# A change to a kernel

A Trainium2 kernel in raw Bass. Each change is traced through the code before it is run; then its result is given, and at the end why.

## The inputs

From the reference program:

~~~python
D_MODEL = 1024
BATCH = 1
SEQ = 512
DEPTH = 2
CHUNK = 64
N_B_LAYERS = DEPTH // 2
N_A_LAYERS = DEPTH - N_B_LAYERS
SSM_EXPAND = 2
SSM_D_INNER = SSM_EXPAND * D_MODEL
SSM_HEAD_DIM = 64
SSM_HEADS = SSM_D_INNER // SSM_HEAD_DIM
SSM_GROUPS = 8
SSM_HEADS_PER_GROUP = SSM_HEADS // SSM_GROUPS
SSM_STATE = 128
SSM_CONV = 4
SSM_CONV_DIM = SSM_D_INNER + 2 * SSM_GROUPS * SSM_STATE
SSM_IN_DIM = 2 * SSM_D_INNER + 2 * SSM_GROUPS * SSM_STATE + SSM_HEADS
SSD_CHUNK = CHUNK
DT_MIN = 0.001
DT_MAX = 0.1
DIFF_HEAD_DIM = 64
DIFF_V_DIM = 2 * DIFF_HEAD_DIM
DIFF_HEADS = D_MODEL // DIFF_V_DIM
DIFF_WIDTH = DIFF_HEADS * DIFF_V_DIM
KV_DIM = DIFF_HEADS * 2 * DIFF_HEAD_DIM + DIFF_WIDTH
Q_BLOCK = 128
ALIBI_MAX_EXP = 8.0
EPS = 1e-5
DEPTH_2 = 1
N_META = 16
D_MIX = D_MODEL
D_POOL = D_MIX // 4
POOL_WINDOWS = (2, 4, 8, 16)
POOL_GROUPS = len(POOL_WINDOWS)
POOL_GW = D_POOL // POOL_GROUPS
D_CONV = D_MIX // 4
CONV_K = 31
D_RNN = D_MIX - D_POOL - D_CONV
RG_HEADS = 8
def setup_inputs(seed=0):
    out = dict(first_inputs(seed))
    for name, value in second_inputs(seed + 1).items():
        if name != "x":
            out[name + "_2"] = value
    return out
def setup_inputs(seed=0):
    import zlib
    import numpy as np
    out = dict(_drawn_inputs(seed))
    spreads = {}
    factors = {'a_conv_b': 4.003,
     'kv_norm_g': 2.69,
     'b_norm_g': 2.713,
     'b_sub_g': 3.797,
     'convb_dw_b_2': 5.932,
     'convb_ln_g_2': 3.73,
     'convb_ln_b_2': 8.0,
     'rg_b_a_2': 62.382,
     'rg_b_x_2': 36.152}
    for name, (base, spread) in spreads.items():
        noise = np.random.default_rng([zlib.crc32(name.encode()), seed]).standard_normal(out[name].shape)
        drawn = base * np.exp(spread * noise) if base else spread * noise
        out[name] = __import__('jax').numpy.asarray(drawn.astype(out[name].dtype))
    for name, factor in factors.items():
        out[name] = (out[name] * factor).astype(out[name].dtype)
    return out
~~~

## The kernel

This version passes the check below. Parts that the changes do not touch are left out, as marked.

~~~python
import math
from contextlib import ExitStack
import concourse.bass as bass
from concourse import mybir
ALU = mybir.AluOpType
ACT = mybir.ActivationFunctionType
AX = mybir.AxisListType
F32 = mybir.dt.float32
F32R = mybir.dt.float32r
P = 128
D = 1024
KT = D // P
# ... lines 13 to 32 left out
U_OUT2 = U_IN2 + 14
U_MLP = U_OUT2 + 8
# ... lines 35 to 79 left out
class Lin:
    def __init__(self, c, k=0, reg=None):
        self.c, self.k, self.reg = c, k, reg
    def __add__(self, n):
        return Lin(self.c + n, self.k, self.reg)
    def __sub__(self, n):
        return self + (-n)
    def __mul__(self, n):
        return Lin(self.c * n, self.k * n, self.reg)
    @property
    def half(self):
        assert self.k % 2 == 0
        return Lin(self.c // 2, self.k // 2, self.reg)
    @property
    def par(self):
        assert self.k % 2 == 0
        return self.c % 2
    @property
    def v(self):
        return self.c if self.reg is None or self.k == 0 else self.reg * self.k + self.c
class Steps:
    def __init__(self, eng, sem):
        self.eng, self.sem, self.base, self.n = eng, sem, Lin(0), 0
    def __call__(self, ins):
        ins.then_inc(self.sem, 1)
        self.n += 1
    def wait(self):
        self.eng.wait_ge(self.sem, (self.base + self.n).v)
    def upto(self, n):
        self.eng.wait_ge(self.sem, (self.base + n).v)
# ... lines 110 to 122 left out
def build(nc, t):
    with ExitStack() as ctx:
        def sb(name, shape, dt=F32):
            return ctx.enter_context(nc.sbuf_tensor(name, shape, dt))
        w_raw = sb("w_raw", [P, 2, KT, P])
# ... lines 128 to 135 left out
        par = sb("par", [P, NPAR])
# ... lines 137 to 151 left out
        arena = sb("arena", [P, ARENA])
# ... lines 153 to 197 left out
        asc = place(2 * P * 10, at=0)
        awt = place(10, P)
        aq = place(2, SEQ, at=KT * T2)
        ak = place(2, SEQ)
        asg = place(2, SEQ)
        avt = place(NT, 2 * P)
        aon = place(SEQ)
        aog = place(SEQ)
        afm2 = place(SEQ)
        dist = place(SEQ)
        lamt = place(4 * 64)
        lamp = place(2, 64)
        mg = place(KT, META)
        sqm = place(KT, META)
        bdw = mixw[:, 0:10 * P].rearrange("p (a b) -> p a b", a=10)
        pwt = mixw[:, 10 * P:14 * P].rearrange("p (a b c) -> p a b c", a=2, b=2)
        rr = place(T2, at=0)
        cu = place(2, DW_K - 1 + T2)
        pls = place(2, POOL_PAD + T2)
        bvt, bgt = pls[:, 0, 0:T2], pls[:, 1, 0:T2]
        dwo = place(2, SEQ)
        cxp = place(POOL_PAD + T2)
        xc = place(4, T2)
        cg = place(4, T2)
        plp = place(2, POOL_PAD + T2)
        pool_sums = ((pls[:, 0, :], pls[:, 1, :]), (cu[:, 0, 0:POOL_PAD + T2], cu[:, 1, 0:POOL_PAD + T2]))
        rtmp = place(8, T2)
        yf = [cu[:, 0, 0:SEQ], cu[:, 1, 0:SEQ], rtmp[:, 0, 0:SEQ], rtmp[:, 4, 0:SEQ]]
        lnt = dwo.rearrange("p a b -> p (a b)").rearrange("p (a b) -> p a b", a=NT)
        def over(name, at, words, dt=F32R, base=None):
            return nc.alloc_sbuf_tensor_at(name, [P, words], dt, offset=(arena_at if base is None else base) + 4 * at)
        def blocks_of(v):
            return v.rearrange("p (k m) -> p k m", m=P)
        sum_pr = arena[:, 0:1024].rearrange("p (k a m) -> p k a m", k=4, a=2)
        sum_q = blocks_of(arena[:, 1024:1536])
        sum_u = blocks_of(mixw[:, 1024:1536])
        keep_m5 = arena[:, 1536:1792]
        keep_u2 = mixw[:, 1536:1792]
        fts = [arena[:, 1792 + 1024 * i:2816 + 1024 * i].rearrange("p (a b) -> p a b", a=2) for i in range(2)]
        pair_raw = (arena[:, 9984:12032].rearrange("p (k a m) -> p k a m", k=KT, a=2),
                    w_raw.rearrange("p u k m -> p (u k m)").rearrange("p (k a m) -> p k a m", k=KT, a=2))
        inv_row = arena[:, 14080:14080 + P]
        res_scaled = arena[:, 0:4 * P].rearrange("p (k m) -> p k m", k=4)
        t_f32 = [fts[1].rearrange("p a (c b) -> p (a c) b", c=2)] + [
            arena[:, at:at + 1024].rearrange("p (k b) -> p k b", k=4) for at in (0, 8960, 8960)]
        def of_four(v):
            return v.rearrange("p (k b) -> p k b", k=4)
        t_hi = [a_hi[:, 0:4, 256:512]] + [of_four(over(f"t{i}_hi", 3840 + 2048 * (i - 2), 1024)[:, :]) for i in (2, 3, 4)]
        t_lo = [a_lo[:, 0:4, 256:512]] + [of_four(over(f"t{i}_lo", 4864 + 2048 * (i - 2), 1024)[:, :]) for i in (2, 3, 4)]
        def slots(a, q, w):
            a = a[:, :].rearrange("p (h k m) -> p h k m", h=2, k=4)
            return {"A": a, "Q": blocks_of(q[:, :]),
                    "PR": w[:, 1, :, :].rearrange("p (k a) m -> p k a m", a=2),
                    "U": w[:, 0, 0:4, :], "D": w[:, 0, 4:8, :]}
        s_hi = slots(over("pair_hi", 12032, 1024), over("q_hi", 0, 512, base=mixw_at), w_hi)
        s_lo = slots(over("pair_lo", 13056, 1024), over("q_lo", 512, 512, base=mixw_at), w_lo)
        top[0] = 6 * T2 + 2 * SEQ
        osb = place(NT, D)
        gout = place(D)
        scratch = place(NT, SEQ)
        S = {}
        for name in (
            "anorm_in par_in con_in tab_in x_in0 x_in1 x_in2 x_in3 meta_in lam_in dist_in bd_in pw_in raw0 raw1 ab_in acs_out gout_in out0 out1 "
            "hi_ready lo_ready unit_done acc_read part_done "
            "act_own dve_own pool_own seg_ready relu_done "
            "consts_set warm_set x_tp x_hi x_lo x_cpv x_cpa dtw_ready xsum_ready xsd_ready rs_ready rb_ready rt_ready "
            "dt_done dt_pre dt_x dt_row dt_exp dt_tok dt_acs dt_tp tok_ready gt_ready tap_ready "
            "pre_silu silu_done mexp_ready dec_ready e_ready tpx_ready cb_ready bt_ready xw_ready m_ready "
            "st_ready s_ready y_ready u_ready gsq_ready gadd_ready gst_ready gsr_ready gsd_ready grs_ready grb_ready un_ready uh_ready "
            "ul_ready "
            "sq_ready ss_ready nst_ready ah_ready al_ready nsd_ready nrs_ready nrb_ready nrt_ready bh_ready bl_ready "
            "sc_ready scs_ready mx_ready ex_ready w_ready wt_tp wt_ready v_half sg_ready o_ready osd_ready "
            "on_ready ont_ready og_ready oh_ready ol_ready "
            "meta_sq s2_ready r1_ready rr_ready "
            "bg_ready tap0_ready dw_ready ln_tp ln_sd ln_shift ln_ready lnb_tp cs_ready pwm_ready xc0_ready "
            "sp_done tanh_done ln_stat xc_ready rg_ready rga_ready at_ready m2_ready mu_ready scan_ready ge_ready yc_ready "
            "pool_ready poolm_ready yf_ready yh_ready yl_ready half_hi half_lo "
            "lam_sum lam_exp sp_pre sp_exp "
            "ft_ready fh_ready fl_ready left_add left_sq left_ready right_add right_done osum_ready ors_ready left_done left_end out_done").split():
            S[name] = ctx.enter_context(nc.semaphore(name))
        for name, before in (("w_raw0", "x_in0"), ("w_raw1", "x_in1"), ("w_sum", "xw_ready"), ("w_hi", "mexp_ready"),
                             ("w_lo", "bt_ready"), ("w_pe", "tpx_ready"), ("w_kept", "dec_ready"), ("w_relu", "gsd_ready"),
                             ("w_added", "s_ready"), ("t_sum", "u_ready"), ("t_hi", "gsr_ready"), ("half_read", "st_ready"),
                             ("res_ready", "un_ready")):
            S[name] = S[before]
        block = ctx.enter_context(nc.Block())
        def bank(i):
            return psum[:, i, :]
        def acc(m):
            return psum[:, m.par, :]
        def acc2(m):
            return psum[:, 2 * m.par:2 * m.par + 2, 0:HALF2]
        def wide_block(w, u):
            return w[:, u.par, :, :].rearrange("p (k a) m -> p k (a m)", k=2)
        def first_values(m):
            return m.reg is None and m.c == M_ATT + 1
        def value_bank(m, half):
            return bank(2) if half and first_values(m) else acc(m + half)
        def value_block(w, u):
            return w[:, u.par, :, :].rearrange("p (k a) m -> p k (a m)", k=4)
        def halves(v):
            return v.rearrange("p (a b) -> p a b", a=2)
        def stat_at(c, n=NT, rows=P):
            return stat[0:rows, c:c + n]
        pe_count, raw_count = {}, {}
        for half in range(2):
            for i in range(PAIRS[half]):
                q = PAIR0[half] + i
                raw_count[q] = 1 + sum(raw_count.get((j, i % 2), 0) for j in range(q))
                raw_count[q, i % 2] = 1
                if i:
                    for name, p in (("M1", q), ("M4", q - 1), ("M6", q), ("M2", q), ("M5", q), ("M7", q), ("M3", q)):
                        pe_count[name, p] = len(pe_count) + 1
                else:
                    for name in ("M1", "M5", "M6", "M2", "M7", "M3"):
                        pe_count[name, q] = len(pe_count) + 1
            pe_count["M4", q] = len(pe_count) + 1
        LO_ORDER = ("Q", "A", "PR", "U", "D")
        def on_pe(name, q):
            return S["w_pe"], USED + pe_count[name, q]
        def on_raw(q):
            return S[f"w_raw{(q - PAIR0[q >= PAIR0[1]]) % 2}"], 16 + 16 * raw_count[q]
        def on_sum(name, q):
            return S["w_sum"], USED + 3 * q + 1 + ("PR", "Q", "U").index(name)
        def on_hi(name, q):
            return S["w_hi"], USED + 5 * q + 1 + LO_ORDER.index(name)
        def on_lo(name, q):
            return S["w_lo"], USED + 5 * q + 1 + LO_ORDER.index(name)
        def on_kept(name, q):
            return S["w_kept"], USED + 3 * q + 1 + ("M1", "U2", "M5").index(name)
        def on_relu(name, q):
            return S["w_relu"], USED + 2 * q + 1 + ("C11", "C21").index(name)
        def on_added(name, q):
            return S["w_added"], USED + 2 * q + 1 + ("C22", "C12").index(name)
        def raw_of(q):
            return pair_raw[(q - PAIR0[q >= PAIR0[1]]) % 2].rearrange("p (h k) a m -> p h k a m", h=2)
        X_SUM, X_SD, X_RS = 0, 4, 8
        G_SD, G_RS, DEC = 12, 16, 20
        G_SUM = X_SUM
        A_MX, A_NB, A_SUM, A_RC = 28, 36, 44, 52
        O_SUM, O_SD, O_RS = 60, 64, 68
        O_LEFT, O_BIAS = G_SD, G_RS
        LAM, SLOPE, EA, LAMS = 72, 73, 74, 94
        N_SD, N_RS, N_R2 = 76, 82, 88
        O_INV = 94
        @block.sync
        def _(sp):
            def load(u, w, k0, col):
                if u.reg is not None or u.c >= 2:
                    sp.wait_ge(S["lo_ready"], (u - 1).v)
                src = w.rearrange("(k p) m -> p k m", p=P)[:, k0:k0 + KT, ds(col.v, P)]
                sp.dma_start(w_raw[:, u.par, :, :], src).then_inc(S[f"raw{u.par}"], 16)
            def group(g, j0=0):
                for j, c in list(enumerate(ssd_cols(g)))[j0:]:
                    load(g * 6 + (U_MAMBA + j), t["a_w_in"], 0, c)
            sp.dma_start(ident, t["consts"][:, K_ID:K_ID + P]).then_inc(S["con_in"], 16)
            for i in range(4):
                if i == 1:
                    load(Lin(U_MAMBA), t["a_w_in"], 0, ssd_cols(Lin(0))[0])
                if i == 3:
                    sp.dma_start(wdt, t["w_dt"]).then_inc(S["raw0"], 16)
                sp.dma_start(x_tok[:, :, 256 * i:256 * i + 256], t["x"].rearrange("(t p) d -> p t d", p=P)
                             [:, :, 256 * i:256 * i + 256]).then_inc(S[f"x_in{i}"], 16)
            group(Lin(0), 1)
            group(Lin(1))
            with sp.Fori(0, 3) as i:
                group(Lin(2, 2, i))
                group(Lin(3, 2, i))
            for k in range(2):
                for m in range(4):
                    load(Lin(U_WOUT + 4 * k + m), t["a_w_out"], k * KT, Lin(m * P))
            with sp.Fori(0, 2) as i:
                for k in range(2):
                    for m in range(2):
                        load(Lin(U_WOUT + 8 + 2 * k + m, 4, i), t["a_w_out"], k * KT, Lin(4 + m, 2, i) * P)
            def head(n):
                u = n * 4 + U_ATT
                k, q, v = head_slots(n)
                load(u + k, t["w_kv"], 0, n * P)
                for j in (q, *v) if q < v[0] else (*v, q):
                    if j == q:
                        load(u + q, t["b_w_in"], 0, n * P)
                    elif odd_head(n):
                        load(u + j, t["b_w_in"], 0, (n + (j - 3)) * P + D)
                    else:
                        load_values(u + j, j - v[0], n * P + D)
            def load_values(u, part, col):
                sp.wait_ge(S["lo_ready"], (u - 1).v)
                src = t["w_kv"].rearrange("(k p) m -> p k m", p=P)[:, 4 * part:4 * part + 4, ds(col.v, 2 * P)]
                sp.dma_start(value_block(w_raw, u), src).then_inc(S[f"raw{u.par}"], 16)
            head(Lin(0))
            head(Lin(1))
            with sp.Fori(0, 3) as i:
                head(Lin(2, 2, i))
                head(Lin(3, 2, i))
            for half in range(2):
                for p in range(4):
                    u = Lin(U_BOUT + 4 * half + p)
                    sp.wait_ge(S["lo_ready"], u.c - 1)
                    sp.dma_start(w_raw[:, u.par, :, :].rearrange("p (k a) m -> p k (a m)", a=2),
                                 t["b_w_out"].rearrange("(k p) m -> p k m", p=P)
                                 [:, 4 * half:4 * half + 4, 2 * P * p:2 * P * p + 2 * P]).then_inc(S[f"raw{u.par}"], 16)
            for n, c in enumerate(IN2_TILES):
                if n >= 12:
                    sp.wait_ge(S["unit_done"], U_IN2 + n - 1)
                load(Lin(U_IN2 + n), t["w_in_2"], 0, Lin(c * P))
            sp.wait_ge(S["unit_done"], U_OUT2 - 1)
            load(Lin(U_OUT2), t["w_out_2"], 0, Lin(0))
# ... lines 406 to 412 stand in the diff
                    load(m + U_OUT2, t["w_out_2"], 0, m * P)
            def load_pair(q):
                i = q - PAIR0[q >= PAIR0[1]]
                src = t["w_up_2"].rearrange("(k p) m -> p k m", p=P)
                c0 = P * (UP_PLAIN + 2 * q if q < PAIR0[1] else 16 + 2 * i)
                sp.dma_start(pair_raw[i % 2].rearrange("p k a m -> p k (a m)"), src[:, :, c0:c0 + 2 * P]
                             ).then_inc(on_raw(q)[0], 16)
            def load_pairs(qs):
                for q in qs:
                    sp.wait_ge(*on_lo("D", q - 2))
                    load_pair(q)
            for m in range(UP_PLAIN):
                load(Lin(U_MLP + m), t["w_up_2"], 0, Lin(m * P))
            load_pair(0)
            sp.wait_ge(S["lo_ready"], U_DOWN)
            load_pair(1)
            load_pairs(range(2, PAIR0[1]))
            sp.wait_ge(*on_lo("D", 5))
            for m in range(8):
                for k in range(2):
                    load(Lin(U_DOWN + 2 * m + k), t["w_down_2"], k * KT, Lin(m * P))
                if m == 2:
                    sp.wait_ge(*on_lo("D", 4))
                    load_pair(PAIR0[1])
            sp.wait_ge(S["lo_ready"], U_LAST)
            load_pair(PAIR0[1] + 1)
            load_pairs(range(PAIR0[1] + 2, PAIR0[1] + PAIRS[1]))
            sp.wait_ge(*on_lo("D", 13))
            for n in range(16):
                u = Lin(U_LAST + n)
                sp.wait_ge(S["lo_ready"], u.c - 1)
                sp.dma_start(wide_block(w_raw, u), t["w_down_2"].rearrange("(k p) m -> p k m", p=P)
                             [:, 16 + 2 * (n % 8):18 + 2 * (n % 8), SEQ * (n // 8):SEQ * (n // 8) + SEQ]
                             ).then_inc(S[f"raw{u.par}"], 16)
            for i in range(NT):
                for f, ready, n in ((0, *(("left_done", i + 1) if i < NT - 1 else ("left_end", 1))), (1, "out_done", i + 1)):
                    sp.wait_ge(S[ready], n)
                    sp.dma_start(t["out"][P * i:P * i + P, SEQ * f:SEQ * f + SEQ],
                                 osb[:, i, SEQ * f:SEQ * f + SEQ]).then_inc(S[f"out{f}"], 16)
            for f in range(2):
                sp.wait_ge(S[f"out{f}"], 16 * NT)
        @block.gpsimd
        def _(pool):
            pool.dma_start(par[:, C_ANORM:C_KVN], t["params"][:, C_ANORM:C_KVN]).then_inc(S["anorm_in"], 16)
            pool.wait_ge(S["x_in3"], 16)
            for c0, c1 in ((0, C_ANORM), (C_KVN, NPAR)):
                pool.dma_start(par[:, c0:c1], t["params"][:, c0:c1]).then_inc(S["par_in"], 16)
            pool.dma_start(dtb, t["a_dt_bias"].partition_broadcast(P)).then_inc(S["par_in"], 16)
            pool.dma_start(h[:, :, 0:META], t["meta_t"]).then_inc(S["meta_in"], 16)
            pool.dma_start(con[:, K_CAUSAL:NCONST], t["consts"][:, K_CAUSAL:NCONST]).then_inc(S["tab_in"], 16)
            pool.wait_ge(S["dt_acs"], 1)
            pool.dma_start(t["acs"], dts[6][96:128, :]).then_inc(S["acs_out"], 16)
            pool.wait_ge(S["acs_out"], 16)
            pool.wait_ge(S["xsum_ready"], NT)
            pool.wait_ge(S["x_tp"], KT)
            def spread(g):
                pool.dma_start(decay_in.rearrange("p h c l -> p (h c l)"),
                               t["acs"][ds((g * HPG).v, HPG), :].rearrange("h l -> (h l)").partition_broadcast(P)
                               ).then_inc(S["ab_in"], 16)
            def exponents(s):
                pool.wait_ge(S["ab_in"], (s * 16 + 16).v)
                nc.gpsimd.tensor_copy(gacs.rearrange("p (c h) -> p c h", h=HPG), tok[:, 0, :, ds((s * HPG).v, HPG)]
                                      ).then_inc(S["pool_own"], 1)
                pool.wait_ge(S["pool_own"], s.v)
                nc.gpsimd.tensor_tensor(mix, decay_in, gacs.rearrange("p (c h) -> p h c", h=HPG).unsqueeze(3)
                                        .to_broadcast([P, HPG, NT, P]), ALU.subtract).then_inc(S["seg_ready"], 1)
            def add_squares(s):
                pool.wait_ge(S["gsq_ready"], (s + 1).v)
                nc.gpsimd.tensor_tensor(gsq[:, 0, :], gsq[:, 0, :], gsq[:, 1, :], ALU.add
                                        ).then_inc(S["gadd_ready"], 1)
            spread(Lin(0))
            with pool.Fori(1, GROUPS) as i:
                pool.wait_ge(S["e_ready"], i * HPG)
                pool.wait_ge(S["seg_ready"], i)
                spread(Lin(0, 1, i))
                add_squares(Lin(-1, 1, i))
                pool.wait_ge(S["grs_ready"], i)
                exponents(Lin(0, 1, i))
            add_squares(Lin(GROUPS - 1))
            pool.wait_ge(S["ul_ready"], GROUPS)
# ... lines 493 to 501 left out
        def _(pe):
            mm, tp = nc.tensor.matmul, nc.tensor.transpose
            def tile_of(u, m, xh, xl, wide, k0=0, first=True, last=True, ks=range(KT), ready=None,
                        begin=None, end=None, lo="lo_ready", free=None, mark=None):
# ... lines 506 to 516 left out
                for i, k in enumerate(ks):
                    if ready is not None:
                        pe.wait_ge(S[ready[0]], ready[1] + i)
                    for n, (wv, xv) in enumerate(((w_hi, xh), (w_hi, xl), (w_lo, xh))):
# ... lines 521 to 528 left out
            def sums(out, v, tiles, ready):
                for i, (c0, cn) in enumerate(tiles):
# ... lines 531 to 533 left out
            def spread(out, col, tiles, ready):
                for i, (c0, cn) in enumerate(tiles):
# ... lines 536 to 602 left out
            def ssd_y(s):
# ... lines 604 to 610 left out
                if s.reg is not None or s.c > 0:
                    pe.wait_ge(S["un_ready"], s.v)
# ... lines 613 to 678 left out
            def wout_first(j, k, ks=range(KT)):
                u = Lin(U_WOUT + 4 * k + j)
                pe.wait_ge(S["lo_ready"], (u + 1).v)
                for n in ks:
                    for i, (wv, xv) in enumerate(((w_hi, b_hi), (w_hi, b_lo), (w_lo, b_hi))):
# ... lines 684 to 734 left out
            def pair_values(u, m, part, tiles):
                pe.wait_ge(S["lo_ready"], (u + 1).v)
                for c in tiles:
# ... lines 738 to 740 left out
                    for k in range(4):
                        for n, (xv, wv) in enumerate(((a_hi, w_hi), (a_lo, w_hi), (a_hi, w_lo))):
# ... lines 743 to 826 left out
            def bout(p, half, j, ks=range(4)):
                u, m = Lin(U_BOUT + 4 * half + p), Lin(M_BOUT + 8 * half + 2 * p + j)
                if ks[0] == 0:
                    pe.wait_ge(S["acc_read"], m.c - 1)
                    pe.wait_ge(S["lo_ready"], u.c + 1)
                for k in ks:
                    x = KT + 4 * half + k
                    for n, (wv, xv) in enumerate(((w_hi, b_hi), (w_hi, b_lo), (w_lo, b_hi))):
# ... lines 835 to 877 left out
            def in2_gate(n, ks=range(KT)):
# ... lines 879 to 882 left out
                for k in ks:
                    ins = mm(bank(2 * m.par), w_raw[:, u.par, k, :], h[:, k, META:T2],
# ... lines 885 to 923 left out
            for i, (c0, cn) in enumerate(TOKENS1):
# ... lines 925 to 931 left out
            for j in range(2):
                for i, (c0, cn) in enumerate(TOKENS1):
# ... lines 934 to 947 left out
            def out2(m, *part, lo="lo_ready"):
                tile_of(m + U_OUT2, m + M_OUT2, b_hi, b_lo, False, 0, True, True, *(part or (range(KT),)), lo=lo)
            u, m = Lin(U_OUT2), Lin(M_OUT2)
            pe.wait_ge(S["acc_read"], m.c - 1)
            pe.wait_ge(S["hi_ready"], u.c + 1)
            for i, k in enumerate((2, 3, 0, 1, 4, 5, 6, 7)):
# ... lines 954 to 957 left out
                ins = mm(acc(m), w_raw[:, u.par, k, :], yf[k] if k < 4 else xc[:, k - 4, META:T2],
# ... lines 959 to 969 left out
            def product(name, q, wh, wl, xh, xl, out, first):
                for k in range(4):
                    for i, (wv, xv) in enumerate(((wh, xh), (wh, xl), (wl, xh))):
# ... lines 973 to 1056 left out
            for n in range(14):
                if n == 8:
                    pe.wait_ge(S["res_ready"], USED + 1)
                    residual_end()
                pe.wait_ge(S["lo_ready"], U_LAST + n + 1)
# ... lines 1062 to 1066 left out
            for tiles in ((0, 1), (2,), (3,)):
                for n in (14, 15):
                    pe.wait_ge(S["lo_ready"], U_LAST + n + 1)
# ... lines 1070 to 1076 left out
        def _(act):
            own = Steps(act, S["act_own"])
            ac = nc.scalar.activation
            def hi(u):
                act.wait_ge(S[f"raw{u.par}"], (u.half * 16 + 16).v)
                if u.reg is not None or u.c >= 2:
                    act.wait_ge(S["unit_done"], (u - 1).v)
                ac(w_hi[:, u.par, :, :], w_raw[:, u.par, :, :], ACT.Copy).then_inc(S["hi_ready"], 1)
            def whole(u):
                act.wait_ge(S[f"raw{u.par}"], (u.half * 16 + 16).v)
                for k in range(KT):
                    ins = ac(w_raw[:, u.par, k, :], w_raw[:, u.par, k, :], ACT.Copy, scale=gfm[:, k:k + 1])
# ... lines 1089 to 1172 left out
            def output_high(s):
                act.wait_ge(S["un_ready"], (s + 1).v)
# ... lines 1175 to 1375 left out
            def gate_sigmoids(j):
# ... lines 1377 to 1379 left out
                for a, c in enumerate((C_BA, C_BX)):
# ... lines 1381 to 1385 left out
                act.wait_ge(S["sp_done"], 1)
                for j in js:
                    r = rtmp[:, 4 * (j % 2), :]
                    own.mark(ac(rtmp[:, 4 * (j % 2) + 2, :], r, ACT.Exp, scale=rga[:, 0, j:j + 1]))
                    ac(rtmp[:, 4 * (j % 2) + 3, :], r, ACT.Tanh, scale=rga[:, 1, j:j + 1]).then_inc(S["tanh_done"], 1)
                    act.wait_ge(S["tanh_done"], j + 1)
                    ac(r, rtmp[:, 4 * (j % 2) + 2, :], ACT.Square).then_inc(S["at_ready"], 1)
            def gate_roots(js):
                for j in js:
                    act.wait_ge(S["m2_ready"], j + 1)
                    m2 = rtmp[:, 4 * (j % 2) + 3, :]
                    ac(m2, m2, ACT.Sqrt).then_inc(S["mu_ready"], 1)
            def gelus(j0):
                act.wait_ge(S["acc_read"], M_IN2 + 12 + j0)
                for j in (j0, j0 + 1):
                    ac(cg[:, j, META:T2], cg[:, j, META:T2], ACT.Gelu_apprx_tanh).then_inc(S["ge_ready"], 1)
            def rnn_high(p):
                for j in (2 * p, 2 * p + 1):
                    act.wait_ge(S["yc_ready"], j + 1)
                    ac(b_hi[:, 4 + j, 0:SEQ], xc[:, j, META:T2], ACT.Copy).then_inc(S["yh_ready"], 1)
            def first_tap_long(j):
                act.wait_ge(S["acc_read"], M_IN2 + 2 * j + 2)
                at = C_DWW + DW_K * j + DW_K - 1
                ac(dwo[:, j, :], cu[:, j, DW_K - 1 + META:DW_K - 1 + T2], ACT.Identity, scale=par[:, at:at + 1],
                   bias=par[:, C_DWB + j:C_DWB + j + 1]).then_inc(S["tap0_ready"], 1)
            def first_tap_short(j):
                act.wait_ge(S["acc_read"], M_IN2 + 5 + j)
                at = C_RGW + 4 * j + 3
                ac(xc[:, j, :], cxp[:, 3:3 + T2], ACT.Identity, scale=par[:, at:at + 1],
                   bias=par[:, C_RGB + j:C_RGB + j + 1]).then_inc(S["xc0_ready"], 1)
            for n in range(11):
                if n in (0, 2):
                    act.wait_ge(S["acc_read"], M_IN2 + n + 1)
                    ac(bgt, bgt, ACT.Sigmoid).then_inc(S["bg_ready"], 1)
                if 1 <= n < 8:
                    hi(Lin(U_IN2 + n + 2))
                if n >= 8:
                    whole(Lin(U_IN2 + n + 2))
                if n in (1, 3):
                    first_tap_long(n // 2)
                if 4 <= n < 8:
                    first_tap_short(n - 4)
                if n == 8:
                    gate_roots((0, 1))
                if n in GATE_STEPS:
                    gate_sigmoids(GATE_STEPS.index(n))
                if n == 7:
                    gate_exps((0, 1))
                if n == 10:
                    gate_exps((2, 3))
            whole(Lin(U_IN2 + 13))
            gate_roots((2, 3))
            act.wait_ge(S["ln_stat"], 1)
            root(stat_at(N_SD), bnag[:, :, 1], eps2, 1.0, S["ln_sd"])
            act.wait_ge(S["ln_shift"], 1)
            for i in range(NT):
                ins = ac(lnt[:, i, :], bank(1 + 2 * (i // 2))[:, 256 * (i % 2):256 * (i % 2) + 256],
                         ACT.Identity, scale=stat_at(N_RS + i, 1), bias=stat_at(N_R2 + i, 1))
            ins.then_inc(S["ln_ready"], 1)
            act.wait_ge(S[f"raw{U_OUT2 % 2}"], (U_OUT2 // 2) * 16 + 16)
            ac(stat[:, DEC:DEC + 1], one, ACT.Copy).then_inc(S["hi_ready"], 1)
            act.wait_ge(S["lnb_tp"], 1)
            for j in range(2):
                ac(dwo[:, j, 0:SEQ], bank(4 + j), ACT.Silu,
                   scale=par[:, C_LNG + j:C_LNG + j + 1],
                   bias=par[:, C_LNB + j:C_LNB + j + 1]).then_inc(S["cs_ready"], 1)
            gelus(0)
            act.wait_ge(S["pwm_ready"], 1)
            for j in range(2):
                ac(yf[2 + j], bank(6 + j), ACT.Copy).then_inc(S["yf_ready"], 1)
            act.wait_ge(S["poolm_ready"], 1)
            for j in range(2):
                ac(yf[j], bank(4 + j), ACT.Copy, scale=par[:, C_PSC + j:C_PSC + j + 1]).then_inc(S["yf_ready"], 1)
            gelus(2)
            hi(Lin(U_OUT2 + 1))
            act.wait_ge(S["yf_ready"], 4)
            for k in (2, 3, 0, 1):
                ac(b_hi[:, k, 0:SEQ], yf[k], ACT.Copy).then_inc(S["yh_ready"], 1)
            rnn_high(0)
            rnn_high(1)
# ... lines 1466 to 1474 stand in the diff
                    hi(m + (U_OUT2 + 2))
                act.wait_ge(S["acc_read"], (m + (M_OUT2 + 1)).v)
                ac(squares_at(m, sq, ssq)[:, 0:SEQ], row(h, m, META, T2), ACT.Square).then_inc(S["sq_ready"], 1)
                ac(row(a_hi, m, 0, SEQ), row(h, m, META, T2), ACT.Copy,
                   scale=par[:, ds((m + C_MLP).v, 1)]).then_inc(S["ah_ready"], 1)
            out2_tile(Lin(0))
            out2_tile(Lin(1))
            with act.Fori(0, 3) as i:
                out2_tile(Lin(2, 2, i))
                out2_tile(Lin(3, 2, i))
            def up(m, between=None):
                act.wait_ge(S["unit_done"], U_MLP + m + 1)
                if m >= 2:
                    act.wait_ge(S["fl_ready"], m - 1)
                v = fts[0][:, m % 2, :]
                ac(v, acc(Lin(M_MLP + m)), ACT.Relu).then_inc(S["acc_read"], 1)
                if between:
                    between()
                act.wait_ge(S["acc_read"], M_MLP + m + 1)
                ac(b_hi[:, m, 0:SEQ], v, ACT.Square)
                ac(v, v, ACT.Square).then_inc(S["fh_ready"], 1)
            def slot_free(name, q):
                half = int(q >= PAIR0[1])
                if q > PAIR0[half]:
                    act.wait_ge(*on_pe({"Q": "M6", "A": "M2", "PR": "M7", "U": "M3", "D": "M4"}[name], q - 1))
                elif name in ("Q", "A"):
                    if half:
                        act.wait_ge(*on_pe("M2", q - 1))
                else:
                    u = (U_DOWN, U_LAST)[half]
                    act.wait_ge(S["unit_done"], u - 1 if name == "PR" else u)
            def pair_hi(name, q):
                slot_free(name, q)
                if name in ("A", "D"):
                    act.wait_ge(*on_raw(q))
                    src = raw_of(q)[:, :, :, 0, :] if name == "A" else raw_of(q)[:, 1, :, 1, :]
                else:
                    act.wait_ge(*on_sum(name, q))
                    src = {"PR": sum_pr, "Q": sum_q, "U": sum_u}[name]
                ac(s_hi[name], src, ACT.Copy).then_inc(on_hi(name, q)[0], 1)
            def keep(name, q):
                if name == "M1":
                    act.wait_ge(*on_pe("M1", q))
                    if q == PAIR0[1]:
                        act.wait_ge(S["acc_read"], M_DOWN + 7)
                    elif q:
                        act.wait_ge(*on_relu("C11", q - 1))
                    out, v = bank(1)[:, 0:256], bank(2 + q % 2)[:, 0:256]
                elif name == "U2":
                    act.wait_ge(*on_pe("M6", q))
                    if q:
                        act.wait_ge(*on_added("C12", q - 1))
                    out, v = keep_u2, bank(2 + q % 2)[:, 0:256]
                else:
                    act.wait_ge(*on_pe("M5", q))
                    if q:
                        act.wait_ge(*on_added("C22", q - 1))
                    out, v = keep_m5, bank(0)[:, 0:256]
                ac(out, v, ACT.Copy).then_inc(on_kept(name, q)[0], 1)
            def first_row(q):
                act.wait_ge(*on_pe("M2", q))
                act.wait_ge(S["fl_ready"], UP_PLAIN + 2 * max(q - 1, 0))
                if q == 1:
                    act.wait_ge(S["t_sum"], USED + T_LOW[1])
                ac(fts[q % 2][:, 0, 0:256], bank(1)[:, 0:256], ACT.Relu).then_inc(on_relu("C11", q)[0], 1)
            def second_row(q):
                act.wait_ge(*on_pe("M4", q))
                ac(fts[q % 2][:, 1, 0:256], bank(2 + q % 2)[:, 0:256], ACT.Relu, scale=-1.0
                   ).then_inc(on_relu("C21", q)[0], 1)
            def right_columns(q):
                act.wait_ge(*on_added("C12", q))
                v = fts[q % 2][:, :, 256:512]
                own.mark(ac(v, v, ACT.Relu))
            def row_of(q):
                return UP_PLAIN + 2 * q if q < PAIR0[1] else 2 * (q - PAIR0[1])
            def squares_high(q):
                act.wait_ge(*on_relu("C21", q))
                ac(b_hi[:, row_of(q):row_of(q) + 2, 0:SEQ], fts[q % 2], ACT.Square).then_inc(S["act_own"], 1)
                own.n += 1
            def squares(q):
# ... lines 1555 to 1655 left out
        def _(dve):
# ... lines 1657 to 1661 left out
            def lo(u):
                dve.wait_ge(S["hi_ready"], (u + 1).v)
                tt(w_lo[:, u.par, :, :], w_raw[:, u.par, :, :], f32(w_hi[:, u.par, :, :]), ALU.subtract
                   ).then_inc(S["lo_ready"], 1)
            def whole(u):
                dve.wait_ge(S["hi_ready"], (u + 1).v)
                nc.vector.memset(bnag[:, u.c % NT, 0:1], 0.0).then_inc(S["lo_ready"], 1)
# ... lines 1669 to 1687 left out
            nc.vector.memset(bnag[:, 1, 0:1], 0.0).then_inc(S["lo_ready"], 1)
# ... lines 1689 to 1838 left out
            def normed(s):
                dve.wait_ge(S["grb_ready"], (s + 1).v)
                tt(gun, y, bank(7).unsqueeze(1).to_broadcast([P, 2, SEQ]), ALU.mult).then_inc(S["un_ready"], 1)
# ... lines 1842 to 2272 left out
            dve.wait_ge(S["hi_ready"], U_OUT2 + 1)
            nc.vector.memset(stat[:, DEC + 1:DEC + 2], 0.0).then_inc(S["lo_ready"], 1)
# ... lines 2275 to 2277 left out
            lo(Lin(U_OUT2 + 1))
            for i, k in enumerate((2, 3, 0, 1)):
# ... lines 2280 to 2283 left out
            def out2_tile(m):
                own.mark(stt(row(h, m, META, T2), row(h, m, META, T2), par[:, ds((m + C_FIN).v, 1)],
                             rt[:, META:T2], ALU.mult, ALU.mult))
                dve.wait_ge(S["unit_done"], (m + (U_OUT2 + 1)).v)
                hm = row(h, m, META, T2)
                tt(hm, hm, acc(m + M_OUT2), ALU.add).then_inc(S["acc_read"], 1)
                if m.reg is None and m.c == 0:
                    u = Lin(U_OUT2 + 2)
                    for i, (hi, ready) in enumerate((("half_hi", "half_lo"), ("hi_ready", "lo_ready"))):
                        dve.wait_ge(S[hi], u.c + 1 if i else 1)
                        tt(w_lo[:, u.par, 4 * i:4 * i + 4, :], w_raw[:, u.par, 4 * i:4 * i + 4, :],
                           f32(w_hi[:, u.par, 4 * i:4 * i + 4, :]), ALU.subtract).then_inc(S[ready], 1)
                else:
                    lo(m + (U_OUT2 + 2))
# ... lines 2298 to 2435 left out
            for n in range(2, 16):
                lo(Lin(U_LAST + n))
                if n == 3:
                    tt(res_scaled, h[:, 4:8, META + SEQ - P:T2], inv_row.unsqueeze(1).to_broadcast([P, 4, P]), ALU.mult
                       ).then_inc(S["res_ready"], 1)
# ... lines 2441 to 2502 left out
        for half in range(2):
# ... lines 2504 to 2515 left out
def kernel(**inputs):
# ... lines 2517 to 2520 left out
    par = np.zeros((P, NPAR), np.float32)
# ... lines 2522 to 2524 left out
    for g in range(GROUPS):
        for j, tile in enumerate((16 + g, 24 + g, 2 * g, 2 * g + 1)):
# ... lines 2527 to 2547 left out
    arrays = {
        "x": x["x"][0], "a_w_in": x["a_w_in"][0], "a_w_out": x["a_w_out"][0], "w_kv": x["w_kv"],
        "b_w_in": x["b_w_in"][0], "b_w_out": x["b_w_out"][0], "w_in_2": x["w_in_2"][0], "w_out_2": x["w_out_2"][0],
# ... lines 2551 to 2563 left out
~~~

## The check

Each version is built for the chip and then run in the instruction-level simulator with its race detector on. The run must end, and the outputs must be finite and agree with the reference within bounds. A version can fail by a data race, a semaphore race, a deadlock, NaN or inf, wrong values, a read of memory that it has not written, or a refusal by the build. The simulator fills memory that was never written with NaN and refuses most reads of bytes that still belong to an earlier tile.

## Change 1, to the kernel above

~~~diff
--- before.py
+++ after.py
@@ -406,7 +406,12 @@
             sp.wait_ge(S["unit_done"], U_OUT2)
             load(Lin(U_OUT2 + 1), t["w_out_2"], 0, Lin(P))
             sp.wait_ge(S["unit_done"], U_OUT2 + 1)
-            load(Lin(U_OUT2 + 2), t["w_out_2"], 0, Lin(2 * P))
+            u = Lin(U_OUT2 + 2)
+            sp.wait_ge(S["lo_ready"], (u - 1).v)
+            for i, (sem, n) in enumerate((("x_in0", 16), (f"raw{u.par}", 16))):
+                sp.dma_start(w_raw[:, u.par, 4 * i:4 * i + 4, :],
+                             t["w_out_2"].rearrange("(k p) m -> p k m", p=P)[:, 4 * i:4 * i + 4, 2 * P:3 * P]
+                             ).then_inc(S[sem], n)
             load(Lin(U_OUT2 + 3), t["w_out_2"], 0, Lin(3 * P))
             with sp.Fori(0, 2) as i:
                 for m in (Lin(4, 2, i), Lin(5, 2, i)):
@@ -1466,9 +1471,12 @@
             def out2_tile(m):
                 if m.reg is None and m.c == 0:
                     u = Lin(U_OUT2 + 2)
-                    act.wait_ge(S[f"raw{u.par}"], (u.half * 16 + 16).v)
                     act.wait_ge(S["unit_done"], u.c - 1)
                     for i, ready in ((0, "half_hi"), (1, "hi_ready")):
+                        if i == 0:
+                            act.wait_ge(S["x_in0"], 32)
+                        else:
+                            act.wait_ge(S[f"raw{u.par}"], (u.half * 16 + 16).v)
                         ac(w_hi[:, u.par, 4 * i:4 * i + 4, :], w_raw[:, u.par, 4 * i:4 * i + 4, :], ACT.Copy
                            ).then_inc(S[ready], 1)
                 else:
~~~

### Trace

1. Hunks.
 - Sync hunk: the single `load` of unit U_OUT2+2 becomes two DMAs into `w_raw[:, u.par, 0:4]` and `[4:8]`. They increment `x_in0` by 16 and `raw{u.par}` by 16, after `lo_ready >= u - 1`.
 - Scalar hunk: the leading wait on `raw` is removed. Half 0 now waits for `x_in0 >= 32`, and half 1 waits for the old `raw` value.

2. Do the two DMAs cover the old load? The old `load` copied k 0..7 of columns 2P..3P. The new halves copy k 0..3 and 4..7 of `2 * P:3 * P`, with the same rearrangement and the same parity slot. Source and destination both have shape [128, 4, 128]. The guard `sp.wait_ge(S["lo_ready"], (u - 1).v)` is what `load` would issue for u.c >= 2, and the `unit_done` wait in front of it remains. Coverage closes.

3. Does `raw{u.par}` still count correctly? One increment of 16 is kept for this unit, so `u.half * 16 + 16` stays valid for it and for later units. It now counts only half 1. A DMA increments through up to 16 engines, and only the full count means landed. Within `raw`, the previous unit of that parity was already waited for before this load, through `lo_ready >= u - 1`.

4. Does ACT read half 0 only after it has landed? `x_in0` gets 16 from the x load at the start and 16 from this half, total 32. The first 16 landed long before. ACT therefore waits for 32, then copies `w_raw[:, par, 0:4]`, and this half is covered. `half_hi` then releases DVE's `lo` of half 0, whose raw bytes are covered through ACT. Half 1 waits for `raw`, then increments `hi_ready`, and DVE waits for that too. No read of the new transfers is left open.

5. Who else uses `x_in0`? The semaphore setup says `("w_raw0", "x_in0")`, followed by `S[name] = S[before]`. So `w_raw0` is the same semaphore. Its users are `load_pair`, which does `.then_inc(on_raw(q)[0], 16)`, and waits on `on_raw(q)`, whose value is `16 + 16 * raw_count[q]`. The leading 16 stands for the x load alone.

6. Numbers for pair 0 (half 0, i = 0): `raw_count[0] = 1 + sum(())` = 1, so `on_raw(0)` is (`x_in0`, 32).
 - Before the change: 16 from x, then 32 once pair 0 landed.
 - After the change: 16, then 32 once the w_out_2 half landed, then 48 once pair 0 landed.
 The wait in `pair_hi("A", 0)`, `act.wait_ge(*on_raw(q))`, is already met during out2. The diff does not change `on_raw` or `raw_count`.

7. Pair 2 (i = 2, parity 0): `raw_count[2]` is 1 + 1 = 2, so the wait is 48. Pair 0 alone now brings the value to 48, while pair 2 brings it to 64. Every later even-slot pair is likewise one transfer short. Parity 1 uses `w_raw1`, that is `x_in1`, which is untouched.

8. Does something else order pair 0's arrival before its read? `load_pair(0)` writes `arena[:, 9984:12032]` after the plain up-loads are issued. `pair_hi("A", 0)` calls `slot_free`; for q = 0 and name "A" it takes the `elif` branch with half 0 and adds no wait. It then reads `raw_of(0)[:, :, :, 0, :]`, which lies in that arena range. Later `raw` or `hi_ready` counts come from other DMAs. The ones waited for before this read belong to the plain up-loads or to loads before them, all issued ahead of `load_pair(0)`, so those counts do not show that pair 0 has landed. The DVE lines forming PR, Q and U are left out; ACT's direct read of block A needs none of them.

9. Is it a race of the semaphore itself? The out2 half reached 32 and was waited for by ACT before `load_pair(0)` could issue. The threshold is therefore met by an ordered but stale increment. What remains unordered is the DMA write of arena 9984..12031 against ACT's read.

10. Ranking: the transfers of unit U_OUT2+2 are sound. The aliased count leaves pair 0's load unordered with its reader on every schedule. Stale values could follow, but the forecast is that the detector reports a data race first.

Verdict before the run: it fails with a data race (chance of passing: 4 in 100).

### Result

The version failed with a data race.

~~~text
RaceCondition: Single-core race (core 0)
READ(arena) without proper synchronization with prior op WRITE(arena) that updates x_in0 to 48, but this READ only waited on x_in0 >= 32. The prior op is SDMA packets on HWDGE queue of SP (qSPDynamicHW) engines 0,1,2,3,4,5,6,7,8,9,10,11,12,13,14,15 (#137 on engine 0).
Prior Instruction I-431 :  SP DMACopy out=[dt.float32@arena_set+9984:[[14248, 128], [256, 8], [1, 256]]] in=[dt.float32@w_up_2_set+512:[[4096, 128], [524288, 8], [1, 256]]] queue=qSPDynamicHW mode=Copy oob_is_err=True cce_op=AluOpType.bypass single_packet=False ant_dge_precooked=True  update:S[x_in0]+=16
Current Instruction I-9499 : DVE TensorTensor wait:S[x_in0]>=32 out=[dt.float32@arena_set:[[14248, 128], [1, 1024]]] in=[dt.float32@arena_set+9984:[[14248, 128], [1, 1024]], dt.float32@arena_set+10112:[[14248, 128], [256, 4], [1024, 2], [1, 128]]] op=AluOpType.add  update:S[xw_ready]++1
~~~

## Trying a fix

Steps 5 to 7 found this fault. The message's WRITE is `load_pair(0)`, which brings `x_in0` to 48. Its READ is DVE's add into `sum_pr`, counted on `xw_ready` (`w_sum`), which waits only for the 32 that `on_raw(0)` still returns. `on_raw` must count the additional 16 on slot 0.

~~~diff
--- before.py
+++ after.py
@@ -317,5 +317,6 @@
             return S["w_pe"], USED + pe_count[name, q]
         def on_raw(q):
-            return S[f"w_raw{(q - PAIR0[q >= PAIR0[1]]) % 2}"], 16 + 16 * raw_count[q]
+            slot = (q - PAIR0[q >= PAIR0[1]]) % 2
+            return S[f"w_raw{slot}"], (16 if slot else 32) + 16 * raw_count[q]
         def on_sum(name, q):
             return S["w_sum"], USED + 3 * q + 1 + ("PR", "Q", "U").index(name)
~~~

Pair 0 now waits for 48 and pair 2 for 64, exactly the totals their transfers reach; later even-slot pairs shift alike, and `w_raw1` keeps its counts. The split load and its wait for 32 stay. `load_pair` takes only the semaphore from `on_raw`, so no increment changes. The risk is a left-out wait that spells out a count on `x_in0`, or a second fault hidden behind this one; both look unlikely. Chance of passing: 92 in 100.

The patched version passed the check.

The run bears out the new counts: the readers of pairs on slot 0 wait for one transfer more, and the forecast risk of a left-out wait with its own count on `x_in0` did not show. The patch cures the fault and adds no order beyond it. Nothing of the split load is given up, though `on_raw` now depends on that borrowed increment. The patched version was not run on a chip.

## Why change 1 failed

The deciding rule is in the code's arithmetic: a wait for an absolute count vouches for a transfer only if every earlier increment of that semaphore, under any alias, is in the count. Before the change the x load was the only one ahead of the pairs, and the leading 16 in `on_raw` covered it. The Trainium skill's DMA page adds that only a DMA's full increment means its data has landed. A chip would therefore be free to read stale bytes in that arena range; not run.

The trace in hindsight. The forecast was right. Steps 5 and 6 decided it, and both hold; the write is the one that step 8 named. Step 8 followed ACT's `pair_hi("A", 0)` read because the DVE sum lines are left out; the reported reader is a DVE add on the same threshold, so step 9 is too narrow where it leaves only ACT's read unordered. Whether ACT's read would also be flagged was not run, and neither was step 7's shortfall for later even pairs, since the failing run stopped at pair 0. The patched version has neither shortfall, because `on_raw` now counts the additional 16 on slot 0.

To carry over. When a transfer borrows an existing semaphore, look up every alias of it and recompute each later absolute threshold; one extra increment lets a later wait pass one transfer early.
